# A change to a kernel

A Trainium2 kernel in raw Bass. Each change is traced through the code before it is run; then its result is given, and at the end why.

## The inputs

From the reference program:

~~~python
D_MODEL = 1024
BATCH = 1
SEQ = 512
DEPTH = 1
LRU_WIDTH = D_MODEL * 5 // 4
LRU_HEADS = 10
LRU_HEAD_DIM = LRU_WIDTH // LRU_HEADS
LRU_C = 8.0
LRU_CONV = 4
POOL_WIDTH = D_MODEL
POOL_WINDOWS = (2, 4, 8, 16)
POOL_GROUPS = len(POOL_WINDOWS)
POOL_GROUP_DIM = POOL_WIDTH // POOL_GROUPS
N_BRANCHES = 2
IN_WIDTH = LRU_WIDTH + POOL_WIDTH + N_BRANCHES * D_MODEL
D_FF = D_MODEL * 11 // 4
FFN_CONV = 3
RMS_EPS = 1e-6
SSM_WIDTH = 512
SSM_GROUP = 16
SSM_GROUPS = SSM_WIDTH // SSM_GROUP
SSM_STATE = 64
ATT_HEADS = 8
ATT_HEAD_DIM = 64
ATT_WIDTH = ATT_HEADS * ATT_HEAD_DIM
KV_LATENT = 128
IDX_HEADS = 4
IDX_HEAD_DIM = 64
TOPK_MAX = 256
Q_BLOCK = 128
FFN_HIDDEN = ((-(-8 * D_MODEL // 3) + 255) // 256) * 256
IN_SIZES = (SSM_WIDTH, ATT_WIDTH, KV_LATENT, IDX_HEADS * IDX_HEAD_DIM, IDX_HEAD_DIM, IDX_HEADS, D_MODEL, D_MODEL)
D_IN = sum(IN_SIZES)
EPS = 1e-6
_drawn_inputs = setup_inputs
def setup_inputs(seed=0):
    out = dict(first_inputs(seed))
    for name, value in second_inputs(seed + 1).items():
        if name != "x":
            out[name + "_2"] = value
    return out
def setup_inputs(seed=0):
    import zlib
    import numpy as np
    out = dict(_drawn_inputs(seed))
    spreads = {}
    factors = {'b_gate': 8.0,
     'ba_f': 8.0,
     'bx_f': 8.0,
     'ba_b': 8.0,
     'bx_b': 8.0,
     'b_pool': 8.0,
     'conv_f_b': 7.528,
     'b_mod_2': 5.779,
     'norm1_g_2': 8.0,
     'ssm_a_re_2': 64.0,
     'ssm_a_im_2': 64.0,
     'ssm_log_dt_2': 64.0,
     'ssm_b_re_2': 64.0,
     'ssm_b_im_2': 64.0,
     'ssm_c_re_2': 64.0,
     'ssm_c_im_2': 64.0,
     'b_ssm_glu_2': 46.898,
     'kv_norm_g_2': 8.0,
     'idx_k_norm_g_2': 8.0,
     'norm2_g_2': 3.892}
    for name, (base, spread) in spreads.items():
        noise = np.random.default_rng([zlib.crc32(name.encode()), seed]).standard_normal(out[name].shape)
        drawn = base * np.exp(spread * noise) if base else spread * noise
        out[name] = jnp.asarray(drawn.astype(out[name].dtype))
    for name, factor in factors.items():
        out[name] = (out[name] * factor).astype(out[name].dtype)
    return out
~~~

## The kernel

This version passes the check below. Parts that the changes do not touch are left out, as marked.

~~~python
from contextlib import ExitStack
import numpy as np
import concourse.bass as bass
from concourse import mybir
F32 = mybir.dt.float32
F32R = mybir.dt.float32r
ALU = mybir.AluOpType
ACT = mybir.ActivationFunctionType
S = 512
UB = 8
NRAW = 4
NHI = 4
NLO = 4
NBLK = 1976
NUNIT = NBLK // UB
# ... lines 16 to 67 left out
NMB, NMC = 5, 10
# ... lines 69 to 78 left out
        self.events, self.gone, self.home, self.before, self.real = {}, {}, {}, {}, False
# ... lines 80 to 88 left out
    def at(self, *name):
        return self.events[name] if self.real else self.events.get(name, (None, 0))
    def freed(self, *name):
        most = {}
        for b in self.before[name]:
            for sem, n in self.gone[b] if self.real else self.gone.get(b, ()):
                if n > most.get(id(sem), (sem, 0))[1]:
                    most[id(sem)] = (sem, n)
        return list(most.values())
class Sig:
    def __init__(self, book, sem, by=1):
        self.book, self.sem, self.by, self.n = book, sem, by, 0
    def tick(self, name=None, *freed):
        self.n += self.by
        if name:
            self.book.note(name, (self.sem, self.n))
        self.release(*freed)
        return self.sem, self.by
    def note(self, *name):
        self.book.note(name, (self.sem, self.n))
    def release(self, *freed):
        for f in freed:
            self.book.free(f, (self.sem, self.n))
# ... lines 112 to 115 left out
        self.eng, self.seen = eng, {}
    def wait_ge(self, *events):
        for sem, value in events:
            if value > self.seen.get(id(sem), 0):
                self.seen[id(sem)] = value
                self.eng.wait_ge(sem, value)
# ... lines 122 to 127 left out
class Units:
# ... lines 129 to 137 left out
    def ahead(self, b=None):
        last = min((self.blocks if b is None else b) // UB + self.depth, NUNIT)
        out = list(range(self.next, last))
        self.next = max(self.next, last)
        return out
class Kit:
    def __init__(self, nc, top, x_d, w_d, mod_d, cond_d, vec_d, cst_d, inv_d, ssm_d, uk_d, spill_d,
# ... lines 145 to 148 left out
        self.cond_d, self.xs_d = cond_d, xs_d
        self.ssm_d, self.uk_d, self.spill_d, self.tab_d, self.out_d = (
            ssm_d, uk_d, spill_d, tab_d, out_d)
        self.plan = []
        self.book = book = Book()
        self.at, self.freed = book.at, book.freed
        def sig(name, by=1):
            s = Sig(book, top.enter_context(nc.semaphore(name)), by)
            self.sigs.append(s)
            return s
        self.sigs = []
        self.pe_done, self.act_done = sig("pe_done"), sig("act_done")
        self.dve_done, self.pool_done = sig("dve_done"), sig("pool_done")
        self.w_hi, self.w_neg = sig("w_hi"), sig("w_neg")
        self.w_lo = [sig(f"w_lo{i}", 16) for i in range(NLO)]
        self.raw_in = [sig(f"raw_in{i}", 16) for i in range(NRAW)]
        self.mod_in = [sig(f"mod_in{i}", 16) for i in range(NMB + NMC)]
        self.x_out = [sig(f"x_out{i}", 16) for i in range(8)]
        self.x_in = [sig(f"x_in{i}", 16) for i in range(8)]
        self.cond_in = sig("cond_in", 16)
# ... lines 169 to 174 stand in the diff
        self.y_out = [sig(f"y_out{i}", 16) for i in range(2)]
        def sb(name, shape, dt=F32):
            return top.enter_context(nc.sbuf_tensor(name, shape, dt))
        self.banks = [top.enter_context(nc.psum_tensor(f"ps{i}", [128, S], F32))[:, :]
                      for i in range(NBANK)]
        self.raw = sb("raw", [128, NRAW, UB * 128])
# ... lines 181 to 185 left out
        self.ident, self.ones, self.tri = (self.cst[:, i, :] for i in range(3))
# ... lines 187 to 190 left out
    def vc(self, name, j=0, n=1):
        return self.vec[:, VOFF[name] + j:VOFF[name] + j + n]
    def sm(self, name, j=0, n=1):
        return self.sml[:, SOFF[name] + j:SOFF[name] + j + n]
# ... lines 195 to 200 left out
    def sb(self, *name):
        return self.place(*self.book.home[name])[0]
    def sr(self, *name):
        return self.place(*self.book.home[name])[1]
    def ps(self, *name):
        return self.banks[self.bank[name]]
# ... lines 207 to 210 left out
def layout(k):
    home, before = k.book.home, k.book.before
# ... lines 213 to 216 left out
        before[name] = [o for o in dict.fromkeys(old) if o is not None]
    def take(*name):
        i, old = free.pop(0)
        put(name, i, 1, [old])
    def run(names, n, top=False):
        have = dict(free)
        i = next(i for i in sorted(have, reverse=top) if all(i + j in have for j in range(n)))
        free[:] = [f for f in free if not i <= f[0] < i + n]
        if len(names) == 1:
            put(names[0], i, n, [have[i + j] for j in range(n)])
        else:
            for j, name in enumerate(names):
                put(name, i + j, 1, [have[i + j]])
    def give(*name):
        i, n = home[name]
        free.extend((i + j, name) for j in range(n))
    def pair(*name):
        take(*name, "hi")
        take(*name, "lo")
    def give_pair(*name):
        give(*name, "hi")
        give(*name, "lo")
    def squares(n, m, keep=0):
        take("sq", n, m)
        if m != keep:
            give("sq", n, m)
# ... lines 243 to 249 stand in the diff
    for m in range(8):
        take("x0", m)
    run([("inv",)], 4)
# ... lines 253 to 255 left out
    normed(1, "h1")
# ... lines 257 to 302 left out
    for m in range(8):
        give_pair("h1", m)
    for m in range(8):
        squares(2, m)
    for m in range(8):
        give_pair("mg1", m)
    rows(2)
# ... lines 310 to 316 stand in the diff
            yield
        run([("trig",)], 2)
        take("tq")
        yield
        run([("tabw",)], 4, top=True)
# ... lines 322 to 347 left out
    for m in range(8):
        take("xw", m)
    for m in range(8):
# ... lines 351 to 353 left out
        if m == 4:
            for n in (0, 1):
# ... lines 356 to 377 stand in the diff
            take("q3", s)
            take("q4", s)
# ... lines 380 to 383 left out
            if s:
                outputs(s - 1)
# ... lines 386 to 392 stand in the diff
    def dsa():
        take("qi", 0)
# ... lines 395 to 458 left out
    def gates():
        for g in range(16):
            for _ in range(3):
                yield
            take("gate", g)
            give("gate", g)
            if g == 15:
                for m in range(8):
                    give_pair("u", m)
                run([("cond", 1)], 2, top=True)
                for i in range(7):
                    run([("mc", i)], 2, top=True)
            yield
    def glu():
        for m in range(8):
            take("sg", m)
            take("side", m)
            for _ in range(3):
                yield
            give("sg", m)
            yield
# ... lines 480 to 483 left out
    for j in range(4):
        give_pair("ys", j)
    take("sg", 8)
    take("sg", 9)
    for m in range(8):
# ... lines 489 to 494 stand in the diff
        give_pair("att", j)
    for m in range(8):
        squares(5, m)
    for m in range(8):
        give_pair("mg2", m)
    rows(5)
    normed(5, "h5")
# ... lines 502 to 517 left out
def tensor_engine(k, T):
    at, sb, sr, done = k.at, k.sb, k.sr, k.pe_done
# ... lines 520 to 524 left out
    def take(*tile):
        i, old = free.pop(0)
        k.bank[tile] = i
        k.book.before[tile] = [old] if old else []
        T.wait_ge(*k.freed(*tile))
        return k.banks[i]
    def give(*tile):
        free.append((k.bank[tile], tile))
# ... lines 533 to 548 left out
    def tile(w, m, ks, pair, norms=()):
# ... lines 550 to 649 left out
    done.release(*[("h2", i, h) for i in range(8) for h in ("hi", "lo")])
    def turn_b(c):
        b = take("s5_turn", c)
# ... lines 653 to 659 stand in the diff
        tile("w_down", m, range(22), "act1", [3, "g"] if m == 7 else ())
# ... lines 661 to 666 stand in the diff
    keep_warm(256)
    to_rows(3)
    keep_warm(480, 256)
# ... lines 670 to 698 stand in the diff
            yield
            if s:
# ... lines 701 to 707 stand in the diff
        tile("w_in_2", 10, range(8), "u")
        yield
# ... lines 710 to 712 left out
        T.wait_ge(at("kw"))
# ... lines 714 to 724 left out
        for t in (3, 2, 1):
            kmax = 128 * (t + 1)
            for hh in range(4):
                rows = slice(64 * (hh % 2), 64 * (hh % 2) + 64)
                b = take("rel_ps", t, hh)
                T.wait_ge(at("qi", hh // 2), at("ki"), at("ki_2"))
                matmul(b[:, 0:kmax], sb("qi", hh // 2)[rows, 128 * t:128 * t + 128],
                       sb("kw")[rows, 0:kmax], start=True, stop=True).then_inc(
                    *done.tick(("rel_ps", t, hh)))
                give("rel_ps", t, hh)
            for rnd in (2, 5, 8, 11, 14):
# ... lines 736 to 742 left out
                elif t == 3 and rnd == 8:
                    b = take("ck_turn")
                    T.wait_ge(at("ck"))
# ... lines 746 to 755 left out
        def latent(hh):
            rows = slice(64 * (hh % 2), 64 * (hh % 2) + 64)
# ... lines 758 to 777 left out
        for hh in range(8):
            rows = slice(64 * (hh % 2), 64 * (hh % 2) + 64)
# ... lines 780 to 810 left out
    def gates():
        for g in range(16):
            b = take("w_in_2", 12 + g)
            for i in range(8):
                block(("w_in_2", 12 + g), i, "u", b, i == 0, i == 7)
                if i in (1, 3, 5):
                    yield
            give("w_in_2", 12 + g)
            if g == 15:
                done.release(*[("u", i, h) for i in range(8) for h in ("hi", "lo")])
            yield
    def glu():
        for m in range(8):
            bs = [take("w_ssm_glu_2", 8 + m), take("w_ssm_glu_2", m)]
            for b, o in zip(bs, (8 + m, m)):
                for i in range(4):
                    block(("w_ssm_glu_2", o), i, "ys", b, i == 0, i == 3)
                    if i == 1:
                        yield
                give("w_ssm_glu_2", o)
                yield
# ... lines 832 to 859 left out
def scalar_engine(k, A):
    at, sb, sr, ps, freed, vc, sm, done = k.at, k.sb, k.sr, k.ps, k.freed, k.vc, k.sm, k.act_done
    act = A.eng.activation
    units = Units(NHI, NHI)
# ... lines 864 to 874 left out
    def weights(n):
        rounded_weights(units.due(n))
    def square(n, m, src, made, scale=1.0, last=False):
        if last:
            A.eng.preload_act_table(ACT.Sqrt)
        A.wait_ge(at(*made), *freed("sq", n, m))
        act(sb("sq", n, m), src, ACT.Square, scale=scale).then_inc(*done.tick(("sq", n, m)))
    def root(n, width):
        A.wait_ge(at("sums", n))
        act(sm("r", 4 * ROOTS.index(n), 4), ps("sums", n)[:, 0:4], ACT.Sqrt, bias=EPS,
            scale=1.0 / width).then_inc(*done.tick(("root", n), ("sums", n)))
    def rounded(pair, m, src, made):
        A.wait_ge(at(*made), *freed(pair, m, "hi"))
        act(sr(pair, m, "hi"), src, ACT.Copy).then_inc(*done.tick((pair, m, "hi")))
    def normed(n, pair, shift=None):
# ... lines 890 to 893 left out
                act(sr(pair, m, "hi"), sb("nf", n, m), ACT.Identity, bias=shift(m)).then_inc(
                    *done.tick((pair, m, "hi")))
            else:
                act(sr(pair, m, "hi"), sb("nf", n, m), ACT.Copy).then_inc(
                    *done.tick((pair, m, "hi")))
# ... lines 899 to 925 left out
    for kind, i in MIX:
# ... lines 927 to 935 left out
        elif kind == "lru_in":
# ... lines 937 to 939 left out
            act(sb("xa", i), ps("w_in", i), ACT.Identity, bias=vc("conv_a_b", i),
                scale=vc("conv_a_w", 20 + i)).then_inc(*done.tick(("xa_tap", i)))
        elif kind == "lru":
# ... lines 943 to 948 left out
            for d in range(2):
                A.wait_ge(at("rr", d, i), at("lam"), *freed("th", d, i))
                act(sb("th", d, i), sb("rr", d, i), ACT.Tanh,
                    scale=sm("half8", 10 * d + i)).then_inc(*done.tick(("th", d, i)))
            for d in range(2):
                A.wait_ge(at("th", d, i))
                act(sb("rr", d, i), sb("rr", d, i), ACT.Exp,
                    scale=sm("neg8", 10 * d + i)).then_inc(*done.tick(("decay", d, i)))
# ... lines 957 to 996 left out
    def up(j):
# ... lines 998 to 1000 left out
        act(sb("up", j), ps("w_up", j), ACT.Identity, bias=vc("conv_f_b", j),
            scale=vc("conv_f_w", 44 + j)).then_inc(*done.tick(("up_tap", j)))
# ... lines 1003 to 1011 left out
    for m in range(8):
        weights(22)
        square("g", m, sb("xw", m), ("x", 3, m), scale=vc("g_final", m), last=m == 7)
        if m < 7:
# ... lines 1016 to 1024 stand in the diff
    root(3, 1024)
    normed(3, "u", lambda m: sm("mod", m))
    for j in range(4):
# ... lines 1028 to 1033 stand in the diff
                j = s // 4
                A.wait_ge(at("s5_skip", j))
                act(sb("xs", j), sb("xs", j), ACT.Gelu_apprx_tanh).then_inc(
# ... lines 1037 to 1042 stand in the diff
            if s:
                outputs(s - 1)
                yield
        outputs(15)
        yield
    def proj(tile, w, scale=1.0, made=None):
        weights(8)
        A.wait_ge(at("w_in_2", w), *freed(*tile))
        act(sb(*tile), ps("w_in_2", w), ACT.Copy, scale=scale).then_inc(
            *done.tick(made or tile, ("w_in_2", w)))
    def dsa():
# ... lines 1054 to 1060 left out
        act(sm("wi", 0, 16).rearrange("p (t n) -> p t n", t=4),
            ps("kw_turn").rearrange("p (t n) -> p t n", t=4)[:, :, 64:68], ACT.Copy,
            scale=0.5).then_inc(*done.tick(("wi",), ("kw_turn",)))
# ... lines 1064 to 1069 left out
        A.eng.dma_start(sb("kw")[64:128], sb("kw")[0:64]).then_inc(*k.ki_in.tick(("ki_2",)))
# ... lines 1071 to 1110 left out
        for hh in range(8):
# ... lines 1112 to 1125 left out
            act(sb("o", hh), ps("o_ps", hh), ACT.Copy).then_inc(
# ... lines 1127 to 1130 left out
    def gates():
        for g in range(16):
            for _ in range(3):
                weights(2)
                yield
            weights(2)
            A.wait_ge(at("w_in_2", 12 + g), *freed("gate", g))
            act(sb("gate", g), ps("w_in_2", 12 + g), ACT.Sigmoid).then_inc(
                *done.tick(("gate", g), ("w_in_2", 12 + g)))
            A.wait_ge(at("gate", g))
            A.eng.dma_start(k.spill_d[g], sb("gate", g)).then_inc(
                *k.gate_io[g].tick(("gate_out", g), ("gate", g)))
            yield
    def glu():
        for m in range(8):
# ... lines 1146 to 1151 left out
            act(sb("side", m), ps("w_ssm_glu_2", 8 + m), ACT.Sigmoid,
                bias=vc("b_ssm_glu_2", 8 + m)).then_inc(
# ... lines 1154 to 1159 left out
    steps = {"d": dsa(), "s": s5(), "g": gates(), "u": glu()}
    for c in ORDER:
        next(steps[c], None)
    for m in range(8):
        weights(4)
# ... lines 1165 to 1171 stand in the diff
        if j > 1:
            weights(8)
# ... lines 1174 to 1176 left out
        if j > 1:
            weights(8)
# ... lines 1179 to 1195 stand in the diff
    scan, copy, memset = V.eng.tensor_tensor_scan, V.eng.tensor_copy, V.eng.memset
    reciprocal = V.eng.reciprocal
# ... lines 1198 to 1202 left out
    def square(n, m, x, made):
        V.wait_ge(at(*made), *freed("sq", n, m))
        tt(sb("sq", n, m), x, x, ALU.mult).then_inc(*done.tick(("sq", n, m)))
# ... lines 1206 to 1209 left out
    def rest(pair, m, src, *freed_by):
        V.wait_ge(at(pair, m, "hi"), *freed(pair, m, "lo"))
        tt(sr(pair, m, "lo"), src, sr(pair, m, "hi").bitcast(F32), ALU.subtract).then_inc(
            *done.tick((pair, m, "lo"), *freed_by))
    def halves(pair, m, src, *freed_by):
        V.wait_ge(done.now(), *freed(pair, m, "hi"))
        copy(sr(pair, m, "hi"), src).then_inc(*done.tick((pair, m, "hi")))
        rest(pair, m, src, *freed_by)
    def normed(n, pair, xname, made, gain, shift=None):
        for m in range(8):
            V.wait_ge(at("rows", n), at(*made, m), *freed("nf", n, m))
            stt(sb("nf", n, m), sb(xname, m), gain(m), ps("rows", n), ALU.mult,
                ALU.mult).then_inc(*done.tick(("nf", n, m), *([("rows", n)] if m == 7 else [])))
            if shift:
                V.wait_ge(at(pair, m, "hi"), *freed(pair, m, "lo"))
                stt(sr(pair, m, "lo"), sb("nf", n, m), shift(m), sr(pair, m, "hi").bitcast(F32),
                    ALU.add, ALU.subtract).then_inc(*done.tick((pair, m, "lo"), ("nf", n, m)))
            else:
                rest(pair, m, sb("nf", n, m), ("nf", n, m))
# ... lines 1229 to 1351 left out
    def constants():
# ... lines 1353 to 1421 left out
        q1, q2 = sb("tq")[:, 0:256], sb("tq")[:, 256:512]
# ... lines 1423 to 1461 left out
    def mod_step(n=1):
        nonlocal steps
        for u in range(steps, steps + n):
# ... lines 1465 to 1467 left out
            last = 19 <= u < 24 or u >= 38
# ... lines 1469 to 1498 left out
    def up(j):
        f, b = sb("up", j), ps("w_up", j)
        V.wait_ge(at("up_tap", j))
        stt(f[:, 1:S], b[:, 0:S - 1], vc("conv_f_w", j), f[:, 1:S], ALU.mult, ALU.add).then_inc(
# ... lines 1503 to 1511 left out
    for j in range(22):
# ... lines 1513 to 1518 left out
        if j == 11:
# ... lines 1520 to 1525 left out
            tt(sm("gs1", 0, 8), sm("gs1", 0, 8), vc("g_final", 0, 8), ALU.mult).then_inc(
# ... lines 1527 to 1529 left out
    glu_1(21)
    def s5_matrices():
# ... lines 1532 to 1538 stand in the diff
        tt(bre, bre, bc(cre, 32), ALU.mult).then_inc(*done.tick())
        tt(bim, bim, bc(cre, 32), ALU.mult).then_inc(*done.tick())
# ... lines 1541 to 1548 stand in the diff
            *done.tick(("x", 3, m), ("w_down", m)))
        add_square("g", m)
        if m == 7:
            square(3, 7, sb("xw", 7), ("x", 3, 7))
        add_square(3, m)
# ... lines 1554 to 1559 stand in the diff
    V.wait_ge(done.now())
    tt(r2, r2, b[:, 4:8], ALU.add).then_inc(*done.tick(("mean2",), ("sums", 3)))
# ... lines 1562 to 1565 left out
    normed(3, "u", "xw", ("x", 3), lambda m: sm("gs1", m), lambda m: sm("mod", m))
    for m in range(8):
# ... lines 1568 to 1573 stand in the diff
                j = s // 4
                V.wait_ge(at("s5_y", j), at("xs", j))
                stt(sb("xs", j), sb("xs", j), vc("ssm_d_2", j), ps("s5_y", j), ALU.mult,
                    ALU.add).then_inc(*done.tick(("s5_skip", j), ("s5_y", j)))
        for s in range(16):
            q1, q2, q3, q4 = (sb(f"q{i}", s) for i in (1, 2, 3, 4))
# ... lines 1580 to 1585 stand in the diff
            V.wait_ge(at("bu", 1, s), *freed("q2", s))
            tt(q2, im, tn, ALU.mult).then_inc(*done.tick(("turn_re", s)))
            V.wait_ge(*freed("q3", s))
            tt(q3, im, tc, ALU.mult).then_inc(*done.tick(None, ("bu", 1, s)))
            V.wait_ge(*freed("q4", s))
            tt(q4, re, tn, ALU.mult).then_inc(*done.tick(("turn_im", s), ("bu", 0, s)))
# ... lines 1592 to 1594 left out
            scan(q1, mag, q1, 0.0, ALU.mult, ALU.add).then_inc(*done.tick(("scan_re", s)))
            V.wait_ge(at("turned_im", s))
            scan(q3, mag, q3, 0.0, ALU.mult, ALU.add).then_inc(*done.tick(("scan_im", s)))
            V.wait_ge(at("scan_im", s))
            tt(q2, tn, q3, ALU.mult).then_inc(*done.tick())
            V.wait_ge(at("scan_re", s))
            tt(q4, tn, q1, ALU.mult).then_inc(*done.tick())
            tt(q1, tc, q1, ALU.mult).then_inc(*done.tick(("back_re", s)))
            tt(q3, tc, q3, ALU.mult).then_inc(
# ... lines 1604 to 1611 left out
    def dsa():
# ... lines 1613 to 1618 left out
        V.wait_ge(at("rows", "ki"), at("kw_turn"))
        stt(sb("kw")[0:64], sb("kw")[0:64], vc("idx_k_norm_g_2")[0:64], ps("rows", "ki")[0:64],
            ALU.mult, ALU.mult).then_inc(*done.tick(("ki",), ("rows", "ki")))
# ... lines 1622 to 1714 left out
    def glu():
        for m in range(8):
            yield
            yield
            yield
            V.wait_ge(at("glu_gate", m), at("w_ssm_glu_2", m))
            stt(sb("side", m), ps("w_ssm_glu_2", m), vc("b_ssm_glu_2", m), sb("side", m), ALU.add,
                ALU.mult).then_inc(*done.tick(("glu_out", m), ("w_ssm_glu_2", m)))
            if m > 3:
                mod_step()
            yield
# ... lines 1726 to 1729 left out
    for m in range(8):
# ... lines 1731 to 1733 left out
            *done.tick(None, ("w_attn_proj_2", m)))
        V.wait_ge(done.now(), at("side", m))
# ... lines 1736 to 1743 stand in the diff
    for m in range(8):
        gated_add(16, m, "w_out_2", 4, 5, 5)
        if m < 6:
            mod_step(2)
        if m == 6:
            mod_bias(24, 16)
            V.wait_ge(at("mod_cols", 24))
            stt(sm("gs2", 0, 8), sm("mod", 32, 8), 1.0, vc("norm2_g_2", 0, 8), ALU.add,
# ... lines 1752 to 1758 stand in the diff
            *done.tick(("f2", j), ("w_ffn_up_2", j)))
        rest("act2", j, sb("f2", j), ("f2", j))
# ... lines 1761 to 1765 left out
        gated_add(40, m, "w_ffn_down_2", 5, 6, 6)
# ... lines 1767 to 1773 stand in the diff
    tt = P.eng.tensor_tensor
    units = Units(NLO, 1)
    def halves(due):
        for u in due:
            P.wait_ge(at("w_neg", u))
            P.eng.dma_start(k.wlo[:, u % NLO, :].bitcast(F32), k.raw[:, u % NRAW, :],
                            accum_op=ALU.add).then_inc(*k.w_lo[u % NLO].tick(("w_lo", u)))
    def weights(n):
        halves(units.due(n))
    def normed():
        halves(units.ahead())
        weights(32)
    P.eng.dma_start(k.vec[:, :], k.vec_d).then_inc(*k.vec_in.tick(("vec",)))
    P.eng.dma_start(k.ident, k.cst_d[0]).then_inc(*k.ident_in.tick(("ident",)))
    P.eng.dma_start(k.tri, k.cst_d[1]).then_inc(*k.tri_in.tick(("tri",)))
    P.wait_ge(at("w_hi", 0))
    tt(k.wlo[:, 0, :], k.raw[:, 0, :], k.whi[:, 0, :].bitcast(F32), ALU.subtract).then_inc(
# ... lines 1791 to 1801 left out
    weights(70 + 8 + 10 + 64)
# ... lines 1803 to 1814 stand in the diff
                j = s // 4
# ... lines 1816 to 1823 stand in the diff
            P.wait_ge(at("turn_re", s))
            tt(q1, q1, q2, ALU.add).then_inc(*done.tick(("turned_re", s)))
            P.wait_ge(at("turn_im", s))
            tt(q3, q3, q4, ALU.subtract).then_inc(*done.tick(("turned_im", s)))
            yield
            P.wait_ge(at("back_re", s))
            tt(q1, q1, q2, ALU.subtract).then_inc(*done.tick(("z_re", s), ("q2", s)))
            P.wait_ge(at("back_im", s))
            tt(q3, q3, q4, ALU.add).then_inc(*done.tick(("z_im", s), ("q4", s)))
# ... lines 1833 to 1839 left out
    def dsa():
# ... lines 1841 to 1858 left out
    def gates():
        while True:
            weights(2)
            yield
    def glu():
        for m in range(8):
            for _ in range(3):
                weights(2)
                yield
            weights(2)
            P.wait_ge(at("glu_out", m), at("sg", m))
            tt(sb("side", m), sb("side", m), sb("sg", m), ALU.mult).then_inc(
                *done.tick(("side", m), ("sg", m)))
            yield
# ... lines 1873 to 1880 left out
    normed()
# ... lines 1882 to 1890 stand in the diff
        if u < NUNIT:
            if u >= NRAW:
                Q.wait_ge(at("w_lo", u - NRAW), at("w_hi", u - NRAW))
            dma(k.raw[:, u % NRAW, :], k.w_d[u]).then_inc(*k.raw_in[u % NRAW].tick(("raw", u)))
    def weights(n):
        for u in units.due(n):
            load(u + NRAW)
    def normed():
        for u in units.ahead():
            load(u + NRAW)
        weights(32)
    for m in range(4, 8):
        dma(sb("x0", m), k.x_d[m]).then_inc(*k.x_in[m].tick(("x0", m)))
# ... lines 1904 to 1907 left out
    dma(k.inv, k.inv_d).then_inc(*k.inv_in.tick(("inv",)))
# ... lines 1909 to 1919 left out
    def load_mod(n=1):
        nonlocal loads
        for u in range(loads, loads + n):
            last = u - (NMB if u < 24 else NMC)
            fresh = u < NMB or 24 <= u < 24 + NMC
            Q.wait_ge(*(freed(*mod_home(u)) if fresh else [at("mod_used", last)]))
            i = u % NMB if u < 24 else NMB + (u - 24) % NMC
            dma(sb(*mod_home(u)), k.mod_d[u]).then_inc(*k.mod_in[i].tick(("mod", u)))
        loads += n
    def store_table(s):
        Q.wait_ge(at("tab_made", s))
        dma(k.tab_d[s], sb("tabw")[:, 2 * S * (s % 2):2 * S * (s % 2 + 1)]).then_inc(
            *k.tab_out[s % 2].tick(("tab_out", s), *([("tabw",)] if s > 13 else [])))
    def load_cond(i):
        Q.wait_ge(*freed("cond", i))
        dma(sb("cond", i), k.cond_d).then_inc(*k.cond_in.tick(("cond_row", i)))
    def save_x(m):
        Q.wait_ge(at("x", 2, m))
        dma(k.xs_d[m], sb("x", m)).then_inc(*k.x_out[m].tick(("x_saved", m), ("x", m)))
    for m in range(8):
# ... lines 1940 to 1942 left out
        Q.wait_ge(*freed("x", m))
        dma(sb("x", m), k.x_d[m]).then_inc(*k.x_in[m].tick(("x", 1, m)))
# ... lines 1945 to 1962 left out
            store_table((j - 5) // 2)
# ... lines 1964 to 1980 stand in the diff
            yield
        for t in (3, 2, 1):
            for rnd in (2, 5, 8, 11, 14):
                if t == 3 and rnd == 2:
                    weights(8)
                if t == 3 and rnd == 5:
                    yield
                    yield
                yield
            weights(8)
            yield
        weights(8)
        while True:
            yield
    def gates():
        while True:
            weights(2)
            yield
    def load_gate(g):
        Q.wait_ge(at("gate_out", g), *freed("sg", g))
        dma(sb("sg", g), k.spill_d[g]).then_inc(*k.gate_io[g].tick(("sg", g)))
    def glu():
        for m in range(8):
            load_gate(m)
            for i in range(4):
                weights(2)
                if i == 3:
                    if m == 1:
# ... lines 2009 to 2015 stand in the diff
            left -= 1
        if c in parts and (c != "g" or left >= 0):
            next(parts[c], None)
    load_gate(8)
    load_gate(9)
# ... lines 2021 to 2026 stand in the diff
    for m in range(8):
# ... lines 2028 to 2030 left out
    normed()
# ... lines 2032 to 2035 left out
            load_mod()
# ... lines 2037 to 2055 stand in the diff
            k.book.real = real
            for s in k.sigs:
                s.n = 0
            def eng(e):
                return Eng(e if real else Counting())
            tensor_engine(k, eng(nc.tensor))
            scalar_engine(k, eng(nc.scalar))
# ... lines 2063 to 2066 left out
def lay_out(inputs, plan):
# ... lines 2068 to 2108 left out
        lo = np.clip(t - wd // 2, 0, S - 1)
        hi = np.clip(t + wd // 2 - 1, 0, S - 1)
        inv[:, g, :] = (1.0 / (hi - lo + 1)).astype(np.float32)
    ssm = np.zeros((128, 4, 16, 32), np.float32)
# ... lines 2113 to 2121 left out
    mod = one["w_mod_2"].T.reshape(48, 128, 1024)
# ... lines 2123 to 2130 left out
def program(nc):
# ... lines 2132 to 2135 left out
    xs = nc.dram_tensor("xs", (8, 128, S), F32, kind="Internal").ap()
# ... lines 2137 to 2146 left out
~~~

## The check

Each version is built for the chip and then run in the instruction-level simulator with its race detector on. The run must end, and the outputs must be finite and agree with the reference within bounds. A version can fail by a data race, a semaphore race, a deadlock, NaN or inf, wrong values, a read of memory that it has not written, or a refusal by the build. The simulator fills memory that was never written with NaN and refuses most reads of bytes that still belong to an earlier tile.

## Change 1, to the kernel above

~~~diff
--- before.py
+++ after.py
@@ -169,6 +169,8 @@
         self.vec_in, self.ident_in, self.tri_in, self.inv_in = (
             sig(n, 16) for n in ("vec_in", "ident_in", "tri_in", "inv_in"))
         self.ssm_in, self.uk_in, self.ki_in = (sig(n, 16) for n in ("ssm_in", "uk_in", "ki_in"))
+        self.wst_in = sig("wst_in", 16)
+        self.st_in = [sig(f"st_in{i}", 16) for i in range(8)]
         self.tab_out = [sig(f"tab_out{i}", 16) for i in range(2)]
         self.tab_in = [sig(f"tab_in{i}", 16) for i in range(3)]
         self.gate_io = [sig(f"gate_io{i}", 16) for i in range(16)]
@@ -243,7 +245,11 @@
     def rows(n):
         give("sq", n, 0)
     def normed(n, pairs):
-        run([(pairs, m, h) for m in range(8) for h in ("hi", "lo")], 16)
+        if n == 5:
+            for m in range(8):
+                pair(pairs, m)
+        else:
+            run([(pairs, m, h) for m in range(8) for h in ("hi", "lo")], 16)
         for m in range(8):
             take("nf", n, m)
             give("nf", n, m)
@@ -310,7 +316,8 @@
     normed(2, "h2")
     for m in range(8):
         give("x", m)
-    run([("ssm",)], 6, top=True)
+    run([("ssm_b",)], 2, top=True)
+    run([("ssm_c",)], 2, top=True)
     run([("uk",)], 2, top=True)
     def constants():
         for _ in range(8):
@@ -356,22 +363,41 @@
                 take("sq5", n)
             for n in (0, 1):
                 give("sq5", n)
+        if m == 5:
+            for h in ("hi", "lo"):
+                run([("bt", h)], 2)
+            give("ssm_b")
     for j in range(22):
         give_pair("act1", j)
+    run([("wst",)], 8)
+    for h in ("hi", "lo"):
+        give("bt", h)
     give("sq", "g", 0)
     rows(3)
     normed(3, "u")
     for j in range(4):
         take("xs", j)
     run([("tbuf",)], 6)
+    for m in range(8):
+        give("xw", m)
+    def stacks(j):
+        pair("xq", j)
+        for s in range(4 * j, 4 * j + 4):
+            take("st", s)
+        give_pair("xq", j)
     def s5():
         def outputs(s):
-            give("q1", s)
-            give("q3", s)
+            for q in (s - 1, s) if s % 2 else ():
+                give("q1", q)
+                give("q3", q)
             if s % 4 == 3:
                 pair("ys", s // 4)
                 give("xs", s // 4)
+        stacks(0)
         for s in range(16):
+            if s % 4 == 2 and s < 14:
+                stacks(s // 4 + 1)
+            give("st", s)
             take("q1", s)
             take("q2", s)
             yield
@@ -386,7 +412,8 @@
                 yield
         outputs(15)
         yield
-        give("ssm")
+        give("ssm_c")
+        give("wst")
         give("tbuf")
         for i in range(7, NMC):
             run([("mc", i)], 2, top=True)
@@ -489,6 +516,7 @@
         if m < 6:
             take("sg", m + 10)
         give("sg", m + 8)
+        take("xz", m)
         pair("mg2", m)
         give("side", m)
     for j in range(4):
@@ -653,7 +681,8 @@
         T.wait_ge(at("s5_b"))
         for j in range(4):
             mm = transpose(b[:, 128 * j:128 * j + 128],
-                           k.ssm[:, c, 4 * j:4 * j + 4, :].rearrange("p s n -> p (s n)"), k.ident)
+                           k.ssm_b[:, c, 4 * j:4 * j + 4, :].rearrange("p s n -> p (s n)"),
+                           k.ident)
         mm.then_inc(*done.tick(("s5_turn", c)))
         give("s5_turn", c)
     for m in range(8):
@@ -661,6 +690,7 @@
         if m == 5:
             turn_b(0)
             turn_b(1)
+            done.release(("ssm_b",))
     done.release(*[("act1", i, h) for i in range(22) for h in ("hi", "lo")])
     keep_warm(480, 256)
     sums([3, "g"], 7)
@@ -670,29 +700,29 @@
     first(FIRST_IN_2, "u")
     to_rows("g")
     def s5():
-        def outputs(s):
-            j, i = divmod(s, 4)
-            rows = slice(32 * i, 32 * i + 32)
-            if i == 0:
+        def outputs(last):
+            if last % 2 == 0:
+                return
+            j, i = divmod(last, 4)
+            if i == 1:
                 take("s5_y", j)
             y = k.ps("s5_y", j)
-            T.wait_ge(at("z_re", s), at("z_im", s))
-            matmul(y[rows], k.ssm[:, 2, s, :], sb("q1", s), start=True, stop=False,
-                   tile_position=(0, 32 * i))
-            matmul(y[rows], k.ssm[:, 3, s, :], sb("q3", s), start=False, stop=True,
-                   tile_position=(0, 32 * i)).then_inc(
-                *done.tick(("s5_y_part", s), ("q1", s), ("q3", s)))
+            for c, z in ((0, "q1"), (1, "q3")):
+                for s in (last - 1, last):
+                    col = 32 * (s % 4)
+                    T.wait_ge(at("z_im" if c else "z_re", s))
+                    matmul(y[col:col + 32], k.ssm_c[:, c, s, :], sb(z, s), start=c == 0, stop=c == 1,
+                           tile_position=(0, col)).then_inc(*done.tick(None, (z, s)))
             if i == 3:
                 done.note("s5_y", j)
                 give("s5_y", j)
         for s in range(16):
             j, i = divmod(s, 4)
-            rows = slice(32 * i, 32 * i + 32)
             for c in range(2):
                 b = take("bu", c, s)
-                T.wait_ge(at("xs", j), at("s5_bt", 1))
-                matmul(b, k.bt[rows, c, j, :], sb("xs", j)[rows], start=True,
-                       stop=True).then_inc(*done.tick(("bu", c, s)))
+                T.wait_ge(at("wst"), at("st", s))
+                matmul(b, k.wst[0:96, i, c, j, :], sr("st", s)[0:96], start=True,
+                       stop=True).then_inc(*done.tick(("bu", c, s), *([("st", s)] if c else [])))
                 give("bu", c, s)
             yield
             yield
@@ -701,7 +731,7 @@
                 outputs(s - 1)
                 yield
         outputs(15)
-        done.release(("ssm",))
+        done.release(("ssm_c",), ("wst",))
         yield
     def dsa():
         tile("w_in_2", 9, range(8), "u")
@@ -1016,9 +1046,9 @@
             square(3, m, sb("xw", m), ("x", 3, m))
         if m == 5:
             for c in range(2):
-                A.wait_ge(at("s5_turn", c), *freed("ssm"))
-                act(k.bt[:, c].rearrange("p j n -> p (j n)"), ps("s5_turn", c),
-                    ACT.Copy).then_inc(*done.tick(("s5_bt", c), ("s5_turn", c)))
+                A.wait_ge(at("s5_turn", c), *freed("bt", "hi"))
+                act(sr("bt", "hi")[:, S * c:S * c + S], ps("s5_turn", c), ACT.Copy).then_inc(
+                    *done.tick(("bt_hi", c)))
     A.wait_ge(at("mean2"))
     act(sm("r2", 0, 4), sm("r2", 0, 4), ACT.Sqrt, bias=EPS * EPS, scale=1.0 / 1024).then_inc(
         *done.tick(("root2",)))
@@ -1028,6 +1058,8 @@
         A.wait_ge(at("w_in_2", j), *freed("xs", j))
         act(sb("xs", j), ps("w_in_2", j), ACT.Copy).then_inc(
             *done.tick(("xs", j), ("w_in_2", j)))
+        if j == 0:
+            rounded("xq", 0, sb("xs", 0), ("xs", 0))
     def s5():
         def outputs(s):
             if s % 4 == 3:
@@ -1037,6 +1069,8 @@
                     *done.tick(("s5_gelu", j)))
                 rounded("ys", j, sb("xs", j), ("s5_gelu", j))
         for s in range(16):
+            if s % 4 == 2 and s < 14:
+                rounded("xq", s // 4 + 1, sb("xs", s // 4 + 1), ("xs", s // 4 + 1))
             yield
             yield
             yield
@@ -1165,7 +1199,7 @@
         rounded("mg2", m, sb("side", m), ("merge2", m))
     for m in range(8):
         weights(8)
-        square(5, m, sb("xw", m), ("x", 5, m), last=m == 7)
+        square(5, m, sb("xz", m), ("x", 5, m), last=m == 7)
     root(5, 1024)
     normed(5, "h5", lambda m: sm("mod", 24 + m))
     for j in range(22):
@@ -1179,17 +1213,17 @@
         rounded("act2", j, sb("f2", j), ("f2", j))
     for m in range(8):
         weights(22)
-        square(6, m, sb("xw", m), ("x", 6, m), last=m == 7)
+        square(6, m, sb("xz", m), ("x", 6, m), last=m == 7)
         if m < 2:
             A.wait_ge(*freed("xg", m))
-            act(sb("xg", m), sb("xw", m), ACT.Copy, scale=vc("final_g_2", m)).then_inc(
+            act(sb("xg", m), sb("xz", m), ACT.Copy, scale=vc("final_g_2", m)).then_inc(
                 *done.tick(("xg", m)))
     root(6, 1024)
     A.wait_ge(at("rows", "6 again"), *freed("row", 6))
     act(sb("row", 6), ps("rows", "6 again"), ACT.Copy).then_inc(*done.tick(("row", 6)))
     for m in (1, 3, 5, 7):
         A.wait_ge(at("x", 7, m))
-        A.eng.dma_start(k.out_d[m], sb("xw", m)).then_inc(*k.y_out[1].tick(("y", m)))
+        A.eng.dma_start(k.out_d[m], sb("xz", m)).then_inc(*k.y_out[1].tick(("y", m)))
 def vector_engine(k, V):
     at, sb, sr, ps, freed, vc, sm, done = k.at, k.sb, k.sr, k.ps, k.freed, k.vc, k.sm, k.dve_done
     tt, ts, stt = V.eng.tensor_tensor, V.eng.tensor_scalar, V.eng.scalar_tensor_tensor
@@ -1532,7 +1566,7 @@
         tv = sb("sq5", 0).rearrange("p (s n) -> p s n", s=16)
         t2v = sb("sq5", 1).rearrange("p (s n) -> p s n", s=16)
         cre, cim = sm("cre", 0, 16), sm("cim", 0, 16)
-        bre, bim = k.ssm[:, 0], k.ssm[:, 1]
+        bre, bim = k.ssm_b[:, 0], k.ssm_b[:, 1]
         V.wait_ge(at("s5_coef"), at("ssm"), *freed("sq5", 0), *freed("sq5", 1))
         tt(tv, bre, bc(cim, 32), ALU.mult).then_inc(*done.tick())
         tt(t2v, bim, bc(cim, 32), ALU.mult).then_inc(*done.tick())
@@ -1541,8 +1575,8 @@
         V.wait_ge(done.now())
         tt(bre, bre, t2v, ALU.subtract).then_inc(*done.tick())
         tt(bim, bim, tv, ALU.add).then_inc(*done.tick())
-        ts(k.ssm[:, 3], k.ssm[:, 3], -1.0, None, ALU.mult).then_inc(
-            *done.tick(("s5_b",), ("sq5", 0), ("sq5", 1), ("ssm",)))
+        ts(k.ssm_c[:, 1], k.ssm_c[:, 1], -1.0, None, ALU.mult).then_inc(
+            *done.tick(("s5_b",), ("sq5", 0), ("sq5", 1)))
     for m in range(8):
         V.wait_ge(at("w_down", m), at("x_back", m))
         tt(sb("xw", m), sb("xw", m), ps("w_down", m), ALU.add).then_inc(
@@ -1554,6 +1588,12 @@
         next(consts, None)
         if m == 4:
             s5_matrices()
+        if m == 5:
+            for c in range(2):
+                half = slice(S * c, S * c + S)
+                V.wait_ge(at("bt_hi", c), *freed("bt", "lo"))
+                tt(sr("bt", "lo")[:, half], ps("s5_turn", c), sr("bt", "hi")[:, half].bitcast(F32),
+                   ALU.subtract).then_inc(*done.tick(("bt_lo", c), ("s5_turn", c)))
     r2, b = k.factor(3, 0, 4), ps("sums", 3)
     V.wait_ge(at("sums", 3))
     ts(r2, b[:, 0:4], EPS, None, ALU.mult).then_inc(*done.tick())
@@ -1568,6 +1608,7 @@
         V.wait_ge(at("rows", "g"), at("x", 3, m))
         stt(sb("xw", m), sb("xw", m), vc("g_final", m), ps("rows", "g"), ALU.mult,
             ALU.mult).then_inc(*done.tick(("x", 4, m), *([("rows", "g")] if m == 7 else [])))
+    rest("xq", 0, sb("xs", 0))
     def s5():
         def outputs(s):
             if s % 4 == 3:
@@ -1580,6 +1621,8 @@
             o = 2 * S * (s % 3)
             tc, tn = sb("tbuf")[:, o:o + S], sb("tbuf")[:, o + S:o + 2 * S]
             re, im = ps("bu", 0, s), ps("bu", 1, s)
+            if s % 4 == 2 and s < 14:
+                rest("xq", s // 4 + 1, sb("xs", s // 4 + 1))
             yield
             V.wait_ge(at("bu", 0, s), at("tab", s), *freed("q1", s))
             tt(q1, re, tc, ALU.mult).then_inc(*done.tick())
@@ -1736,8 +1779,8 @@
         tt(f, f, fb, ALU.add).then_inc(*done.tick(("merge2", m), ("sg", m + 8)))
         rest("mg2", m, f, ("side", m))
     def gated_add(col, m, w, old, new, n):
-        V.wait_ge(at(w, m), at("x", old, m))
-        stt(sb("xw", m), ps(w, m), sm("mod", col + m), sb("xw", m), ALU.mult, ALU.add).then_inc(
+        V.wait_ge(at(w, m), at("x_back_2", m) if old == 4 else at("x", old, m))
+        stt(sb("xz", m), ps(w, m), sm("mod", col + m), sb("xz", m), ALU.mult, ALU.add).then_inc(
             *done.tick(("x", new, m), (w, m)))
         add_square(n, m)
     V.wait_ge(at("mod_cols", 0))
@@ -1752,7 +1795,7 @@
                 ALU.mult).then_inc(*done.tick(("gain2",)))
     inverse(5)
     V.wait_ge(at("gain2"))
-    normed(5, "h5", "xw", ("x", 5), lambda m: sm("gs2", m), lambda m: sm("mod", 24 + m))
+    normed(5, "h5", "xz", ("x", 5), lambda m: sm("gs2", m), lambda m: sm("mod", 24 + m))
     for j in range(22):
         V.wait_ge(at("silu", j), at("w_ffn_up_2", j))
         tt(sb("f2", j), ps("w_ffn_up_2", j), sb("f2", j), ALU.mult).then_inc(
@@ -1767,7 +1810,7 @@
     inverse(6)
     for m in range(2, 8):
         V.wait_ge(at("rows", 6), at("x", 6, m))
-        stt(sb("xw", m), sb("xw", m), vc("final_g_2", m), ps("rows", 6), ALU.mult,
+        stt(sb("xz", m), sb("xz", m), vc("final_g_2", m), ps("rows", 6), ALU.mult,
             ALU.mult).then_inc(*done.tick(("x", 7, m)))
 def gpsimd_engine(k, P):
     at, sb, sr, freed, done = k.at, k.sb, k.sr, k.freed, k.pool_done
@@ -1803,12 +1846,15 @@
     normed()
     weights(8 * 40)
     weights(8 * 22)
-    normed()
     def load_table(s):
         if s < 16:
             P.wait_ge(*([at("back_im", s - 3)] if s > 2 else freed("tbuf")), at("tab_out", s))
             P.eng.dma_start(sb("tbuf")[:, 2 * S * (s % 3):2 * S * (s % 3 + 1)],
                             k.tab_d[s]).then_inc(*k.tab_in[s % 3].tick(("tab", s)))
+    halves(units.ahead())
+    for s in range(3):
+        load_table(s)
+    weights(32)
     def s5():
         def outputs(s):
             if s % 4 == 3:
@@ -1816,8 +1862,6 @@
                 P.wait_ge(at("ys", j, "hi"), *freed("ys", j, "lo"))
                 tt(sr("ys", j, "lo"), sb("xs", j), sr("ys", j, "hi").bitcast(F32),
                    ALU.subtract).then_inc(*done.tick(("ys", j, "lo"), ("xs", j)))
-        for s in range(3):
-            load_table(s)
         for s in range(16):
             q1, q2, q3, q4 = (sb(f"q{i}", s) for i in (1, 2, 3, 4))
             yield
@@ -1882,9 +1926,9 @@
     weights(42 * 8 - 16 + 8 * 22)
     for m in range(2):
         P.wait_ge(at("row", 6), at("xg", m), at("sq", 6, m))
-        tt(sb("xw", m), sb("xg", m), sb("row", 6), ALU.mult).then_inc(*done.tick(("x", 7, m)))
+        tt(sb("xz", m), sb("xg", m), sb("row", 6), ALU.mult).then_inc(*done.tick(("x", 7, m)))
 def sync_engine(k, Q):
-    at, sb, freed = k.at, k.sb, k.freed
+    at, sb, sr, freed = k.at, k.sb, k.sr, k.freed
     dma = Q.eng.dma_start
     units = Units(NRAW - 1)
     def load(u):
@@ -1964,17 +2008,50 @@
     for m in range(8):
         Q.wait_ge(*freed("xw", m), at("x_saved", m))
         dma(sb("xw", m), k.xs_d[m]).then_inc(*k.x_in[m].tick(("x_back", m)))
-    Q.wait_ge(*freed("ssm"))
-    dma(k.ssm, k.ssm_d).then_inc(*k.ssm_in.tick(("ssm",)))
+    Q.wait_ge(*freed("ssm_b"), *freed("ssm_c"))
+    dma(k.ssm_b, k.ssm_d[:, 0:2]).then_inc(*k.ssm_in.tick())
+    dma(k.ssm_c, k.ssm_d[:, 2:4]).then_inc(*k.ssm_in.tick(("ssm",)))
     Q.wait_ge(*freed("uk"))
     dma(k.uk, k.uk_d).then_inc(*k.uk_in.tick(("uk",)))
     for m in range(8):
         weights(22)
         if m:
             store_table(8 + m)
-    normed()
+    for u in units.ahead():
+        load(u + NRAW)
+    Q.wait_ge(*freed("wst"), at("bt_hi", 1), at("bt_lo", 1))
+    for i in range(4):
+        for h, part in enumerate(("hi", "hi", "lo")):
+            dma(sr("wst")[32 * h:32 * h + 32, 2 * S * i:2 * S * (i + 1)].bitcast(F32),
+                sr("bt", part)[32 * i:32 * i + 32].bitcast(F32)).then_inc(
+                *k.wst_in.tick(("wst",) if i == 3 and h == 2 else None))
+    k.wst_in.release(("bt", "hi"), ("bt", "lo"))
+    weights(32)
+    def stacks(j):
+        for s in range(4 * j, 4 * j + 4):
+            i = s % 4
+            Q.wait_ge(*freed("st", s), at("xq", j, "hi"), at("xq", j, "lo"))
+            for h, part in enumerate(("hi", "lo", "hi")):
+                dma(sr("st", s)[32 * h:32 * h + 32].bitcast(F32),
+                    sr("xq", j, part)[32 * i:32 * i + 32].bitcast(F32)).then_inc(
+                    *k.st_in[s % 8].tick(("st", s) if h == 2 else None))
+            k.st_in[s % 8].release(("xq", j, "hi"), ("xq", j, "lo"))
+    def s5():
+        stacks(0)
+        for s in range(16):
+            if s % 4 == 2 and s < 14:
+                stacks(s // 4 + 1)
+            yield
+            yield
+            yield
+            if s:
+                yield
+        yield
     def dsa():
         weights(16)
+        for m in range(8):
+            Q.wait_ge(at("x", 4, m))
+            dma(k.xs_d[m], sb("xw", m)).then_inc(*k.x_out[m].tick(("x_saved_2", m), ("xw", m)))
         yield
         weights(8)
         for _ in range(6):
@@ -2009,7 +2086,7 @@
                         load_cond(1)
                     load_mod((0, 3, 3, 2, 2, 0, 1, 1)[m])
                 yield
-    parts = {"d": dsa(), "g": gates(), "u": glu()}
+    parts = {"d": dsa(), "s": s5(), "g": gates(), "u": glu()}
     left = 64
     for c in ORDER:
         if c == "g":
@@ -2021,6 +2098,8 @@
     for m in range(8):
         if m < 6:
             load_gate(m + 10)
+        Q.wait_ge(*freed("xz", m), at("x_saved_2", m))
+        dma(sb("xz", m), k.xs_d[m]).then_inc(*k.x_in[m].tick(("x_back_2", m)))
         weights(4)
         if m in (0, 2):
             load_mod()
@@ -2037,19 +2116,20 @@
     weights(8 * 22)
     for m in (0, 2, 4, 6):
         Q.wait_ge(at("x", 7, m))
-        dma(k.out_d[m], sb("xw", m)).then_inc(*k.y_out[0].tick(("y", m)))
+        dma(k.out_d[m], sb("xz", m)).then_inc(*k.y_out[0].tick(("y", m)))
     for g in range(16):
         Q.wait_ge(at("sg", g))
     for m in range(8):
-        Q.wait_ge(at("x_back", m))
+        Q.wait_ge(at("x_back_2", m))
     Q.wait_ge(at("y", 6), at("y", 7))
 def build(nc, *tensors):
     with ExitStack() as top:
         k = Kit(nc, top, *tensors)
         layout(k)
         k.inv = k.sb("inv").rearrange("p (g n) -> p g n", g=4)
-        k.ssm = k.sb("ssm")[:, 0:2048].rearrange("p (c s n) -> p c s n", c=4, s=16)
-        k.bt = k.sb("ssm")[:, 2048:3072].rearrange("p (c j n) -> p c j n", c=2, j=4)
+        k.ssm_b, k.ssm_c = (k.sb(n).rearrange("p (c s n) -> p c s n", c=2, s=16)
+                            for n in ("ssm_b", "ssm_c"))
+        k.wst = k.sr("wst").rearrange("p (i c j n) -> p i c j n", i=4, c=2, j=4)
         k.uk = k.sb("uk").rearrange("p (c n) -> p c n", c=2)
         k.pt = k.sb("pt").rearrange("p (k n) -> p k n", k=4)
         for real in (False, True):
~~~

### Trace

1. The hunks in order.
- Kit: new semaphores `wst_in` and `st_in[0..7]`, each stepping by 16.
- layout: `normed(5)` takes pairs singly; `ssm` (6 slots) splits into `ssm_b` and `ssm_c` (2 each); new tiles `bt` hi/lo (2 each), `wst` (8), `xq`, `st`, `xz`; `xw` is given after `tbuf`; `q1`/`q3` are given in pairs.
- tensor: the transposes read `ssm_b`; `bu` becomes a 96-row product of `wst` and `st`; `s5_y` runs on pairs.
- scalar and vector: `bt` hi and lo from `s5_turn`; `xq` hi and lo from `xs`; late work moves from `xw` to `xz`.
- gpsimd: `load_table(0..2)` moves ahead of `weights(32)`.
- sync: `ssm` in two DMAs, 12 `wst` DMAs, three `st` DMAs per s, saves of `xw` and reloads to `xz`, and a new part `s`.
- build: views for `ssm_b`, `ssm_c`, `wst`.

2. Shapes. `ssm_b` is 2 slots of 512, or 1024 = 2·16·32. `wst` is 4096 = 4·2·4·128. The `wst` DMA for i writes columns 1024i to 1024i+1023 on partitions 32h to 32h+31, from 32 rows of a 1024-wide `bt` part. Transposed row 32i+n holds s = 4j+i, so `k.wst[0:96, i, c, j, :]` is [96,128] for that s. The `st` tile is [96,512] with the same three row groups. Weights are (hi, hi, lo) and data (hi, lo, hi), which gives hi·hi + hi·lo + lo·hi. The dropped lo·lo term is tiny. Rows 96 to 127 are unwritten, and both operands stop at 96.

3. Does one semaphore over several DMAs let a wait pass early? The skill's DMA page says that two DMAs in flight on one semaphore make intermediate counts meaningless. `("wst",)` is noted at the twelfth tick, 192, which needs every DMA whole. `("ssm",)` is noted at 32, after both. `("st", 0)` is 48 on `st_in[0]`, the sum of its three.

4. `st_in[0]` serves s = 0 and s = 8. Could s = 8 add to it while 48 is still awaited? `stacks(2)` waits for `xq 2 hi`, which ACT makes at s = 6. ACT at s = 4 ran `outputs(3)`, needing `s5_skip 0`, hence `s5_y 0`, hence `z` of 0 to 3, hence `bu` of 0 to 3, whose PE waits were on `st` 0 to 3. The same chain at s = 10 covers `st` 4 to 7 before 12 to 15. The reuse is ordered.

5. `s5_turn`: ACT reads it into hi and no longer releases it; DVE waits `at("bt_hi", c)`, reads the same bank, and its tick frees it. The two readers never overlap on a bank. The `bt` parts are released at `wst_in` 192, when their readers are done. `ssm_b` is released after both PE transposes, and PE waited `s5_b`, the last DVE write, which also covers the negated `ssm_c`.

6. `xs`: DVE rewrites `xs j` at `s5_skip`. ACT's reading for `xq j` precedes it because `rest("xq", j, ...)` waits for hi, and that `rest` is an earlier DVE instruction. For j = 0 it stands before s5; for j = 1, 2, 3 at s = 2, 6, 10, ahead of the skips. The DMA waits for both `xq` halves.

7. `s5_y` pairs: for last = 1, the order is q1 of 0 and 1 into partitions 0–31 and 32–63 with `start`, then q3 of 0 and 1. The skill's PSUM page says that a first matmul clears bits on its bank and written quadrants only, so start at quadrant 1 leaves quadrant 0's partial sum accumulating. At last = 3 the bank is already taken, and `done.note` carries the final PE count.

8. `xw` to `xz`: DVE produces `("x", 4, m)`; sync waits for it, stores to `xs_d[m]`, and frees `xw`. The old `x_back` read of `xs_d[m]` finished first, since DVE waited for it. The reload waits `x_saved_2` and `freed("xz", m)`. `gated_add` with old = 4 waits `x_back_2`; later adds wait DVE ticks. The printed late users now name `xz`, among them squares 5 and 6, `normed(5)`, `xg`, pool's two rows, both output loops. Counts on `x_in[m]` climb through awaited steps.

9. Deadlock by the moved tables? Pool runs `halves(units.ahead())` before `freed("tbuf")`. The slots come from earlier owners: act1 (PE), `nf` (DVE). Sync runs its ahead loads first, then waits on `wst`, whose predecessors and `bt_lo` belong to the w_down phase. None needs pool's later `weights(32)`.

10. Sync's `s` part blocks at s = 2 for `xq 1`, made by ACT at the same ORDER position, from `xs 1`, stored before s5. Neither depends on a later sync load. `stacks(0)` might sit in `xw` slots, freed in dsa's first step, if `s` led ORDER; ORDER and the free list are in left-out lines.

11. Does sync's generator outlast ORDER? It yields 16·3 + 15 + 1 = 64 times, as the printed PE and ACT parts do, and sync calls `next(parts[c], None)` with a default. The layout part does work after its last yield, so a 65th `s`, or a separate drain, must run it. A 65th `s` in ORDER would not raise StopIteration while building. The `left` counter hints at surplus `g` entries only; the left-out ORDER and lines 480–483 decide, and the printed lines do not show such an entry.

12. Space cannot be totalled. `ssm` shrinks by two slots, `xw` is freed during s5, and single takes replace the run of 16 at `normed(5)`. The new operands are legal as printed: DVE and ACT read PSUM, DMA touches only SBUF and DRAM, and raw `wlo` already takes DMA bytes for rounded matmuls through a bitcast.

13. No certain fault appears. The riskiest new access is the PE read of `st` with its reused semaphore, closed by `T.wait_ge(at("wst"), at("st", s))` and the chain in step 4. The residual danger is a slot cycle in unseen order. The forecast is a pass.

Verdict before the run: it passes the check (chance of passing: 66 in 100).

### Result

The version passed the check.

## Why change 1 passed

A near version failed with a semaphore race:

~~~text
SemaphoreRace: Activation (I-8578) waits for semaphore $153 wst_in >= 176, which can be met by SP (I-13801) (incremented it to 16), SP (I-13802) (incremented it to 32), SP (I-13803) (incremented it to 48), SP (I-13804) (incremented it to 64), SP (I-13805) (incremented it to 80), SP (I-13806) (incremented it to 96), SP (I-13807) (incremented it to 112), SP (I-13808) (incremented it to 128), SP (I-13809) (incremented it to 144), SP (I-13810) (incremented it to 160), SP (I-13811) (incremented it to 176) and also by SP (I-13802) (incremented it to 32), SP (I-13803) (incremented it to 48), SP (I-13804) (incremented it to 64), SP (I-13805) (incremented it to 80), SP (I-13806) (incremented it to 96 [cut]
~~~

From that version to this one:

~~~diff
--- before.py
+++ after.py
@@ -246,5 +246,9 @@
         give("sq", n, 0)
     def normed(n, pairs):
-        run([(pairs, m, h) for m in range(8) for h in ("hi", "lo")], 16)
+        if n == 5:
+            for m in range(8):
+                pair(pairs, m)
+        else:
+            run([(pairs, m, h) for m in range(8) for h in ("hi", "lo")], 16)
         for m in range(8):
             take("nf", n, m)
@@ -372,9 +376,9 @@
     rows(3)
     normed(3, "u")
-    for m in range(8):
-        give("xw", m)
     for j in range(4):
         take("xs", j)
     run([("tbuf",)], 6)
+    for m in range(8):
+        give("xw", m)
     def stacks(j):
         pair("xq", j)
@@ -2021,5 +2025,6 @@
             dma(sr("wst")[32 * h:32 * h + 32, 2 * S * i:2 * S * (i + 1)].bitcast(F32),
                 sr("bt", part)[32 * i:32 * i + 32].bitcast(F32)).then_inc(
-                *k.wst_in.tick(("wst",) if i == 3 and h == 2 else None, ("bt", part)))
+                *k.wst_in.tick(("wst",) if i == 3 and h == 2 else None))
+    k.wst_in.release(("bt", "hi"), ("bt", "lo"))
     weights(32)
     def stacks(j):
@@ -2030,5 +2035,6 @@
                 dma(sr("st", s)[32 * h:32 * h + 32].bitcast(F32),
                     sr("xq", j, part)[32 * i:32 * i + 32].bitcast(F32)).then_inc(
-                    *k.st_in[s % 8].tick(("st", s) if h == 2 else None, ("xq", j, part)))
+                    *k.st_in[s % 8].tick(("st", s) if h == 2 else None))
+            k.st_in[s % 8].release(("xq", j, "hi"), ("xq", j, "lo"))
     def s5():
         stacks(0)
~~~

The weak place is the new semaphores that several sync DMAs share: `wst_in` and the eight of `st_in`. Twelve `wst` DMAs tick `wst_in` by 16, up to 192, and no wait stands between them.

The near version freed each half inside the tick, `("bt", part)`. The last hi copy is i = 3, h = 1, the eleventh tick, so `("bt", "hi")` was freed at 176. The message shows exactly that: Activation I-8578 waits for `wst_in >= 176`, met by SP I-13801 to I-13811 and also by a set that begins at I-13802, without I-13801; the message is cut before that set ends. The message does not name the waiting tile; likely it is a later one that reuses a hi slot.

The DMA page of the Trainium skill states the rule: DMAs in flight complete in no fixed order, and a shared count short of the total does not say whose data landed. At 176 a hi copy may still be reading.

`k.wst_in.release(("bt", "hi"), ("bt", "lo"))` after the loop frees both at 192, which needs all twelve. `k.st_in[s % 8].release(...)` does likewise for `xq`: 48 for s = 0, where the near lines freed lo at 32. That second race was not run. `("wst",)` at 192 and `("st", s)` after its third DMA were already full totals.

On a chip. No chip run of this version is shown, and a pass in the simulator leaves that open.

The trace in hindsight. The forecast was right. Step 5 decided it: "The `bt` parts are released at `wst_in` 192", the number on which the near version differs, resting on the rule that step 3 took from the DMA page. Step 4 closes reuse of `st_in` between s and s + 8. The release of `xq` was not counted; the code frees it only after each group's third DMA. Steps 9 to 11 rested partly on left-out lines: the owners of the `tbuf` slots and `ORDER`. The result settles that the build ends and that no slot cycle or StopIteration arises; step 12's open space total also fits.

To carry over. When several DMAs in flight tick one semaphore, check the count recorded for freeing each source as well as the one for the finished tile: each awaited value must count every DMA on it whose increment is ordered neither after the wait nor after the increments that the wait counts.
